# A change to a kernel

A Trainium2 kernel in raw Bass. Each change is traced through the code before it is run; then its result is given, and at the end why.

## The inputs

From the reference program:

~~~python
D_MODEL = 1024
BATCH = 1
SEQ = 256
DEPTH = 1
MIX_WIDTH = D_MODEL
MLSTM_WIDTH = MIX_WIDTH // 2
MLSTM_HEADS = 4
MLSTM_HEAD_DIM = MLSTM_WIDTH // MLSTM_HEADS
MLSTM_CHUNK = 128
MLSTM_M_INIT = -1e30
HYENA_WIDTH = MIX_WIDTH - MLSTM_WIDTH
HYENA_GROUPS = 4
HYENA_GROUP_DIM = HYENA_WIDTH // HYENA_GROUPS
HYENA_ORDER = 2
HYENA_DIRS = 2
HYENA_BANDS = 16
HYENA_EMB_DIM = 1 + 2 * HYENA_BANDS
HYENA_FILTER_HIDDEN = 64
HYENA_WINDOW_SHIFT = 0.05
HYENA_SLOW_DECAY = -math.log(1e-2) / 1.5
HYENA_FAST_DECAY = -math.log(1e-2) / 0.3
SHORT_CONV = 3
N_GATE_COLS = 4 * MLSTM_HEADS
PROJ_COLS = 4 * MLSTM_WIDTH + N_GATE_COLS + (HYENA_ORDER + 1) * HYENA_WIDTH
N_EXPERTS = 16
EC_CAPACITY_FACTOR = 2
EXPERT_FF = 2 * D_MODEL
RMS_EPS = 1e-6
DEPTH_2 = 2
CTX_LEN = 256
GRID_W = 64
HEAD_DIM = 64
NA_HEADS = 6
NA_WIN_ROWS = 8
NA_WIN_COLS = 16
GLA_HEADS = 4
GLA_DK = 32
GLA_DV = 64
GLA_RANK = 16
GLA_GATE_NORM = 16.0
GLA_CHUNK = 64
GQA_Q_HEADS = 6
GQA_KV_HEADS = 2
Q_BLOCK = 128
def setup_inputs(seed=0):
    out = dict(first_inputs(seed))
    for name, value in second_inputs(seed + 1).items():
        if name != "x":
            out[name + "_2"] = value
    return out
def setup_inputs(seed=0):
    import zlib
    import numpy as np
    out = dict(_drawn_inputs(seed))
    spreads = {}
    factors = {'g_mix': 4.938,
     'conv_qk_b': 23.071,
     'mlstm_norm_g': 8.0,
     'hy_freq': 3.54,
     'hyena_norm_g': 5.263,
     'g_ffn': 3.836,
     'g_final': 3.102,
     'ctx_2': 4.089,
     'b_ada_2': 5.517,
     'na_rpb_2': 64.0,
     'gla_wa2_2': 6.03,
     'gla_ba_2': 57.158,
     'gla_norm_w_2': 8.0,
     'gqa_qnorm_w_2': 8.0,
     'gqa_knorm_w_2': 8.0}
    for name, (base, spread) in spreads.items():
        noise = np.random.default_rng([zlib.crc32(name.encode()), seed]).standard_normal(out[name].shape)
        drawn = base * np.exp(spread * noise) if base else spread * noise
        out[name] = jnp.asarray(drawn.astype(out[name].dtype))
    for name, factor in factors.items():
        out[name] = (out[name] * factor).astype(out[name].dtype)
    return out
~~~

## The kernel

This version passes the check below. Parts that the changes do not touch are left out, as marked.

~~~python
from contextlib import ExitStack
import concourse.bass as bass
from concourse import mybir
import numpy as np
ALU = mybir.AluOpType
ACT = mybir.ActivationFunctionType
AX = mybir.AxisListType
F32 = mybir.dt.float32
P = 128
D = 1024
KD = D // P
T = 256
TT = T // P
W = 512
H = 4
NG = 16
NE = 16
CAP = 2 * T // NE
FF = 2 * D
EPS = 1e-6
LN_EPS = 1e-5
NEG = -1e30
SLOT = 4096
RING = 4
ALPHA = 4.0 ** 0.25
NB = 8
TWO_PI = [6.28125, 8117 / 2 ** 22]
# ... lines 28 to 33 left out
COLS = COLS1 + [("c2", 16)] + [(f"{n}_{l}", w) for l in range(2) for n, w in COLS2]
def offsets(parts):
    at, out = 0, {}
    for name, width in parts:
        out[name] = (at, at + width)
        at += width
    return out, at
# ... lines 41 to 46 left out
def tables():
# ... lines 48 to 57 left out
    t["slots"] = np.tile(np.arange(CAP), (P, 1))
    s = np.arange(T, dtype=f8)
    ang = 2 * np.pi * np.outer(s, s) / (2 * T)
    def tiles(a):
        return a.reshape(TT, P, -1).transpose(1, 0, 2).reshape(P, -1)
# ... lines 63 to 82 left out
    t["neg_col"] = np.tile(np.where((c[None] >= c0[:, None]) & (c[None] < c0[:, None] + 16), 0, NEG), (2, 1))
# ... lines 84 to 86 left out
    t["rope_c"], t["rope_s"] = np.tile(np.cos(an).T, (2, 1)), np.tile(np.sin(an).T, (2, 1))
# ... lines 88 to 102 left out
def features():
    t = np.linspace(0.0, 1.0, T, dtype=np.float32)[:, None]
    w = (2.0 * np.pi * np.arange(T, dtype=np.float32)[:, None] / T).astype(np.float32)
    bands = np.linspace(1e-4, 15, 16, dtype=np.float32)[None]
    z = np.concatenate([t, np.cos(bands * w), -np.sin(bands * w)], -1)
    return np.ascontiguousarray(z.T.astype(np.float32))
def build(nc, I, out):
    ctx = ExitStack()
    with ctx:
        def sb(name, shape):
            return ctx.enter_context(nc.sbuf_tensor(name, shape, F32))
        def sem(name):
            return ctx.enter_context(nc.semaphore(name))
# ... lines 116 to 122 left out
        XC = sb("XC", [P, KD, 2 * T])
        xT = XC[:, :, 0:T]
        arena = sb("arena", [P, 28700])
        def at(start, *shape):
            n = int(np.prod(shape))
            v = arena[:, start:start + n]
            if len(shape) == 2:
                v = v.rearrange("p (a b) -> p a b", b=shape[1])
            if len(shape) == 3:
                v = v.rearrange("p (a b c) -> p a b c", b=shape[1], c=shape[2])
            return v
        def pc(name, j=0, n=1):
            a = pcol[name][0] + j
            return par[:, a:a + n]
        def tb(name):
            return tab[:, slice(*tcol[name])]
        ident, ones = tb("ident"), tb("ones")
# ... lines 140 to 143 left out
        def bc(ap, axis, *shape):
            return ap.unsqueeze(axis).to_broadcast([ap.shape[0], *shape])
        E = at(0, 4 * H, T)
        def KS(o, which, n, k=1):
            return at(((2 * o + which) * TT + n) * W, k * W)
        KR, KI = at(4096, 2 * TT, W), at(6144, 2 * TT, W)
        KB = at(8192, 2, W)
        hxp = at(9216, 12, T + 2)
        Y = at(9216, 2 * TT, W)
# ... lines 153 to 174 left out
        G = at(27640, TT, NG)
        LF, AB, LG, FI, AC, MX, EM = (at(27672 + 16 * i, TT, 2, H) for i in range(7))
        MD, MF = at(27784, TT, 2, H), at(27800, TT, 2, H)
# ... lines 178 to 198 left out
        CT = at(11264, 4, T)
# ... lines 200 to 205 left out
        def tb2(name):
            return arena[:, slice(*tcol2[name])]
# ... lines 208 to 214 left out
        U = at(2400, KD, 2 * T)
        ex = at(2400, 2, 2 * T)
        hat = at(3424, 2, 2, T)
        AT = at(4448, 8, T)
        naq, nak, nav = at(6496, 3, 2 * T), at(8032, 3, 2 * T), at(9568, 4, 384)
# ... lines 220 to 222 left out
        HID = at(6496, 22, 2 * T)
        oT = at(17760, KD, 2 * T)
        gsq, S0, grt, ktok = at(17760, 2, 2 * T), at(18784, 2, T), at(20320, 2, 2 * T), at(21344, 4, P)
        grow = at(20320, 5, P)
        WW = at(21856, 42, 64)
        la, B, og, AB2 = at(24544, 2, 2 * T), at(25568, 2, 2 * T), at(26592, 2, 2 * T), at(26592, 2, 2 * T)
        dgt = at(24544, 448)
        sarg, khat, qe = at(27616, 4, T), at(27616, 2, T), at(28128, 2, T)
        Pr, PT = at(24544, 3, 2 * T), at(26080, 2, 4, P)
        mu, rs2, sga = at(24544, 2 * T), at(25056, 2 * T), at(25568, 2, 2 * T)
        ps = [ctx.enter_context(nc.psum_tensor(f"ps{b}", [P, 512], F32)) for b in range(NB)]
# ... lines 234 to 236 left out
        def open_bank(pe, name):
            n = len(place)
            assert name not in place, name
            b, use = place[name] = (n % NB, n // NB)
            if use:
                pe.wait_ge(free[b], use)
            return ps[b]
        def close_bank(ins, name):
            ins.then_inc(full[place[name][0]], 1)
        def read_bank(eng, name):
            b, use = place[name]
            eng.wait_ge(full[b], use + 1)
            return ps[b]
        def chain(eng, own):
            said = {}
            def count(s):
                said[s.name] = said.get(s.name, 0) + 1
                return said[s.name]
            def step(ins, sem=None, frees=None):
                if frees is not None:
                    b, use = place[frees]
                    sem, value = free[b], use + 1
                else:
                    sem = sem or own
                    value = count(sem)
                ins.then_inc(sem, 1)
                eng.wait_ge(sem, value)
            def tell(sem):
                count(sem)
                eng.sem_inc(sem, 1)
# ... lines 267 to 274 left out
        pad_ready, gsq_used, gsqrt_ready = sem("pads_ready"), sem("gqa_squares_used"), sem("gqa_square_roots")
# ... lines 276 to 311 left out
        def cols(w, a, n):
            return w.rearrange("(k p) n -> p k n", p=P)[:, :, a:a + n]
        def rows(w, a, n):
            return w.rearrange("(k p) n -> p k n", p=P)[:, a:a + n, :]
# ... lines 316 to 323 left out
        UNITS = 16
        GROUPS = NE // 4
# ... lines 326 to 330 left out
        def moe_source(kind, u, i):
            e, f = 4 * i + u // 4, 512 * (u % 4)
            if kind == "down":
                return I["w_down"][0, e, f:f + 512, :].rearrange("(k p) n -> p k n", p=P)
            return I["w_" + kind][0, e].rearrange("(k p) n -> p k n", p=P)[:, :, f:f + 512]
        def moe_slot(m):
            n = n_before + m
            v = ring[:, n % RING, :]
            return (v.rearrange("p (a b) -> p a b", b=D if moe[m][0] == "down" else 512), landed[n % RING], n // RING + 1)
        stream += [("expert", None)] * (GROUPS * len(moe))
        for l in range(2):
            wi, wo = I["w_in_2"][l], I["w_out_2"][l]
            stream += [(n + str(l), cols(wi, a, w)) for n, a, w in
                       (("gl_qkv", 1152, 512), ("gl_g", 1664, 288), ("ga_q", 1952, 384), ("ga_kv", 2336, 256),
                        ("na_q", 0, 384), ("na_k", 384, 384), ("na_v", 768, 384))]
            stream += [(f"wo{j}{l}", cols(wo, 512 * j, 512)) for j in range(2)]
            stream += [(f"fi{j}{l}", I["w_ffn_in_2"][l].rearrange("(k p) (h n) -> p k h n", p=P, h=2)[:, :, :, 256 * j:256 * j + 256])
                       for j in range(11)]
            stream += [(f"fo{m}{l}", I["w_ffn_out_2"][l].rearrange("(k p) n -> p k n", p=P)[:, :, P * m:P * m + P]) for m in range(KD)]
        STREAMS = [[0, 1], [0]]
        RUNS = [[0, 1], [2]]
        LEVELS = [256, 128, 64, 32, 16, 8, 4, 2, 1]
# ... lines 353 to 358 left out
        def slot(n, src):
            a = src.shape[1]
            b = int(np.prod(src.shape[2:]))
            return ring[:, n % RING, 0:a * b].rearrange("p (a b) -> p a b", b=b)
# ... lines 363 to 365 left out
        def ada_steps(tiles, rows, turn):
            at_step = [0]
            def take_steps(count=1):
                for _ in range(count):
                    i = at_step[0]
                    at_step[0] += 1
                    assert i <= len(tiles)
                    if i < len(tiles):
                        rows(*tiles[i])
                    if i:
                        turn(*tiles[i - 1])
            return take_steps
        def pe_second(pe, take, release, release_with):
            mm, tr = nc.tensor.matmul, nc.tensor.transpose
            for l in range(2):
                L = str(l)
                nq = (2 - l) * T
                def fm(name, w, c, n, width=P, src=U, kt=KD, modulated=None):
                    b = open_bank(pe, name + L)
                    for k in range(kt):
                        if modulated is not None:
                            pe.wait_ge(u_ready, KD * modulated + k + 1)
                        m = mm(b[0:width, 0:n], w[:, k, c:c + width], src[:, k, 0:n], start=(k == 0), stop=(k == kt - 1))
                    close_bank(m, name + L)
                def tm(name, w, c, width, t, b, o):
                    for k in range(KD):
                        m = mm(b[:, o:o + width], U[:, k, P * t:P * t + P], w[:, k, c:c + width], start=(k == 0), stop=(k == KD - 1))
                    return m
                w = take("gl_qkv" + L)
                fm("gl_q", w, 0, nq, modulated=2 * l)
                fm("gl_k", w, P, 2 * T)
                for t in range(0, 4, 2):
                    b = open_bank(pe, f"gl_v{t}{L}")
                    for i in range(2):
                        m = tm("gl_v", w, 2 * P, T, t + i, b, T * i)
                    close_bank(m, f"gl_v{t}{L}")
                release_with(f"gl_v2{L}")
                w = take("gl_g" + L)
                fm("gl_g0", w, 0, nq)
                fm("gl_g1", w, P, nq)
                fm("gl_lr", w, 2 * P, 2 * T, 32)
                release_with("gl_lr" + L)
                w = take("ga_q" + L)
                for c in range(3):
                    fm(f"ga_q{c}", w, P * c, nq)
                release_with("ga_q2" + L)
                w = take("ga_kv" + L)
                fm("ga_k0", w, 0, 2 * T)
                b = open_bank(pe, "ga_k1" + L)
                for i in range(2):
                    for k in range(KD):
                        m = mm(b[64 * i:64 * i + 64, :], w[:, k, 64 * (1 - i):64 * (1 - i) + 64], U[:, k, :], start=(k == 0), stop=(k == 7))
                close_bank(m, "ga_k1" + L)
                b = open_bank(pe, "ga_v" + L)
                for t in range(4):
                    m = tm("ga_v", w, P, P, t, b, P * t)
                close_bank(m, "ga_v" + L)
                release_with("ga_v" + L)
                for n, width in (("na_q", nq), ("na_k", 2 * T)):
                    w = take(n + L)
                    for c in range(3):
                        fm(f"{n}{c}", w, P * c, width)
                    release_with(f"{n}2{L}")
                w = take("na_v" + L)
                for t in range(4):
                    b = open_bank(pe, f"na_v{t}{L}")
                    close_bank(tm("na_v", w, 0, 384, t, b, 0), f"na_v{t}{L}")
                release_with(f"na_v3{L}")
                pe.wait_ge(proj_ready, l + 1)
                pe.wait_ge(s_tab2, 48)
                for d in range(2):
                    b = open_bank(pe, f"z{d}{L}")
                    close_bank(mm(b[:], wa2[0:32, l, d, :], gllr[0:32, :], start=True, stop=True), f"z{d}{L}")
                for q, chunks in enumerate(((0, 1, 2), (3, 4))):
                    nj = nq // P if q == 0 else 4
                    b = open_bank(pe, f"gn{q}{L}")
                    for i, c in enumerate(chunks):
                        pe.wait_ge(gsq_ready, 5 * l + c + 1)
                        for j in range(nj):
                            m = mm(b[32 * j:32 * j + 32, P * i:P * i + P], halves, gsq[:, c % 2, P * j:P * j + P], start=True, stop=True)
                        if c < 2:
                            m.then_inc(gsq_used, 1)
                    close_bank(m, f"gn{q}{L}")
                for c in range(5):
                    nj = nq // P if c < 3 else 4
                    pe.wait_ge(groot_ready, 2 * l + (1 if c < 3 else 2))
                    b = open_bank(pe, f"gb{c}{L}")
                    for j in range(nj):
                        m = mm(b[:, P * j:P * j + P], spread[0:32 * nj, j, :], grow[0:32 * nj, c, :], start=True, stop=True)
                    close_bank(m, f"gb{c}{L}")
                for c in range(5):
                    pe.wait_ge(gnorm_ready, 5 * l + c + 1)
                    b = open_bank(pe, f"rot{c}{L}")
                    close_bank(mm(b[:, 0:T], tb2("rope_r"), gaq[:, c, 0:T], start=True, stop=True), f"rot{c}{L}")
                pe.wait_ge(khat_ready, l + 1)
                b = open_bank(pe, "kt" + L)
                for d in range(2):
                    for t in range(2):
                        m = tr(b[:, P * (2 * d + t):P * (2 * d + t) + P], khat[:, d, P * t:P * t + P], ident)
                close_bank(m, "kt" + L)
                pe.wait_ge(ktok_ready, l + 1)
                b = open_bank(pe, "S" + L)
                for d in range(2):
                    for t in range(2):
                        m = mm(b[:, T * d:T * d + T], ktok[:, 2 * d + t, :], glv[:, 2 + t, :], start=(t == 0), stop=(t == 1))
                close_bank(m, "S" + L)
                for si, st in enumerate(STREAMS[l]):
                    run = RUNS[l][si]
                    A, Dg = [], []
                    for h in range(4):
                        A.append(open_bank(pe, f"ga{h}{st}{L}"))
                        Dg.append(open_bank(pe, f"gd{h}{st}{L}"))
                    for n, m_ in enumerate(LEVELS):
                        if m_ > 1:
                            pe.wait_ge(lev_ready, 8 * run + n + 1)
                        pairs = []
# ... lines 482 to 492 left out
                        for i, (s0, t0, q, p0, c0) in enumerate(pairs):
                            for h in range(4):
                                hp = slice(32 * h, 32 * h + 32)
                                if m_ > 1:
                                    kh, qh = hat[hp, n % 2, 0, s0:s0 + q], hat[hp, n % 2, 1, t0:t0 + q]
# ... lines 498 to 529 left out
                def scores(n):
                    kind, h, qt = units[n]
                    b = open_bank(pe, f"sc{n}{L}")
                    hp = slice(64 * (h % 2), 64 * (h % 2) + 64)
                    keys = slice(0, 2 * T) if qt < 2 else slice(T, 2 * T)
                    q, k = (naq[hp, h // 2], nak[hp, h // 2]) if kind == "na" else \
                           (gaq[hp, h // 2], gaq[hp, 3 + (h // 3 != h % 2)])
                    biased = kind == "na" and qt < 2
# ... lines 538 to 543 left out
                def turn(n):
                    kind, h, qt = units[n]
                    pe.wait_ge(pn_ready, NU0 * l + n + 1)
                    b = open_bank(pe, f"pt{n}{L}")
                    for k in range(4 if qt < 2 else 2):
                        m = tr(b[:, P * k:P * k + P], Pr[:, n % 3, P * k:P * k + P], ident)
                    close_bank(m, f"pt{n}{L}")
                def values(n):
                    kind, h, qt = units[n]
                    kts = range(4) if qt < 2 else range(2, 4)
                    pe.wait_ge(pt_ready, NU0 * l + n + 1)
                    b = open_bank(pe, f"ov{n}{L}")
                    hp = slice(64 * (h % 2), 64 * (h % 2) + 64)
                    for i, k in enumerate(kts):
                        v = nav[:, k, 64 * h:64 * h + 64] if kind == "na" else gav[:, k, 64 * (h // 3):64 * (h // 3) + 64]
                        m = mm(b[hp, 0:P], v, PT[:, n % 2, i, :], start=(i == 0), stop=(i == len(kts) - 1))
                    close_bank(m, f"ov{n}{L}")
# ... lines 561 to 571 left out
                def mean(r, k):
                    pe.wait_ge(res_ready, KD * (2 * l + r) + k + 1)
                    name = f"lm{r}{L}"
                    b = ps[place[name][0]] if k else open_bank(pe, name)
                    m = mm(b[:, 0:nq], ones, XC[:, k, 0:nq], start=(k == 0), stop=(k == KD - 1))
                    if k == KD - 1:
                        close_bank(m, name)
                def variance(r):
                    b = open_bank(pe, f"lv{r}{L}")
                    for k in range(KD):
                        pe.wait_ge(csq_ready, KD * (2 * l + r) + k + 1)
                        m = mm(b[:, 0:nq], ones, U[:, k, 0:nq], start=(k == 0), stop=(k == KD - 1))
                    close_bank(m, f"lv{r}{L}")
# ... lines 585 to 611 left out
        def _(pe):
            mm = nc.tensor.matmul
            taken = [0]
            def take(name):
                n = taken[0]
                assert stream[n][0] == name, (stream[n][0], name)
                taken[0] += 1
                pe.wait_ge(landed[n % RING], landing[n])
                return slot(n, stream[n][1])
            def release(ins):
                ins.then_inc(drained, 1)
                freed.append((drained, 1 + sum(s is drained for s, _ in freed)))
            def release_with(name):
                b, use = place[name]
                freed.append((full[b], use + 1))
            def fmajor(name, w, j, src, n=256, ktiles=KD):
                b = open_bank(pe, name)
                for i in range(2):
                    for k in range(ktiles):
                        m = mm(b[:, T * i:T * i + T], w[:, k, P * (j + i):P * (j + i) + P], src[:, k, :],
                               start=(k == 0), stop=(k == ktiles - 1))
                close_bank(m, name)
                return m
            def ada_rows(name, j):
                if j == 0 and name == "ada":
                    pe.wait_ge(c_ready, 1)
                if j == 0 and name == "ada0_":
                    pe.wait_ge(c2_ready, 1)
                w = take(f"{name}{j}")
                b = open_bank(pe, f"row_{name}{j}")
                for k in range(KD):
                    g = k % 4
                    m = mm(b[32 * g:32 * g + 32, :], cpad[:, k, :], w[:, k, :], start=(k < 4), stop=(k >= 4))
                close_bank(m, f"row_{name}{j}")
                release_with(f"row_{name}{j}")
            turned = [0]
            def ada_turn(name, j):
                n = 1 if name == "ada" else 2
                turned[0] += 1
                pe.wait_ge(row_ready, turned[0])
                b = open_bank(pe, f"col_{name}{j}")
                for i in range(4):
                    m = mm(b[:, n * i:n * i + n], stages[name][:, j % 2, P * i:P * i + P], tb("pick")[:, 0:n], start=True, stop=True)
                close_bank(m, f"col_{name}{j}")
# ... lines 656 to 691 left out
            def sums(name, src, count):
                pe.wait_ge(sq_ready, count)
                b = open_bank(pe, name)
                for k in range(KD):
                    m = mm(b[:, 0:T], ones, src[:, k, :], start=(k == 0), stop=(k == KD - 1))
                close_bank(m, name)
# ... lines 698 to 854 left out
                def arrive(kind, u):
                    v, s, uses = moe_slot(moe.index((kind, u)))
                    pe.wait_ge(s, i * (16 * len(moe) // RING) + 16 * uses)
                    return v
                def gate_up(u):
                    j = u // 4
                    pe.wait_ge(hid_done, i * UNITS + (u + 1))
                    for kind, bank, done in (("gate", 0, gate_done), ("up", 2, up_done)):
                        w = arrive(kind, u)
                        for k in range(KD):
                            for c in range(4):
                                m = mm(ps[bank + u % 2][32 * c:32 * c + 32, 0:P], xcur[:, k, CAP * j:CAP * j + CAP],
                                       w[:, k, P * c:P * c + P], start=(k == 0), stop=(k == KD - 1))
                        m.then_inc(done, 1)
# ... lines 869 to 899 left out
            def a(out_, in_, f, **kw):
                return nc.scalar.activation(out_, in_, f, **kw)
            def a_rows(name, j):
                b = read_bank(act, f"row_{name}{j}")
                if j >= 2:
                    read_bank(act, f"col_{name}{j - 2}")
                step(a(stages[name][:, j % 2, :], b[:], ACT.Copy), frees=f"row_{name}{j}")
                tell(row_ready)
# ... lines 908 to 927 left out
            def root(name, out_, n, k):
                read_bank(act, name)
                step(a(out_, ps[place[name][0]][:, 0:n], ACT.Sqrt, scale=1.0 / D, bias=tb("eps")), frees=name)
                tell(root_ready)
# ... lines 932 to 985 left out
        def act_moe(act, step, tell, ada2):
            a = nc.scalar.activation
            def root(name):
                b = read_bank(act, name)
                step(a(rs, b[:, 0:T], ACT.Sqrt, scale=1.0 / D, bias=tb("eps")), frees=name)
                tell(root_ready)
# ... lines 992 to 1010 left out
                def silu(u):
                    act.wait_ge(gate_done, i * UNITS + (u + 1))
                    a(sg[:, u % 2, :], ps[u % 2][:, 0:P], ACT.Silu).then_inc(sg_ready, 1)
# ... lines 1014 to 1019 left out
            root("ssf")
        def modulated(dve, step, tell, gain, scale, shift, k, src):
            v = nc.vector
            tt, ts, stt = v.tensor_tensor, v.tensor_scalar, v.scalar_tensor_tensor
# ... lines 1024 to 1037 left out
            def turned(name, j):
                b = read_bank(dve, f"col_{name}{j}")
                if name == "ada":
                    step(tt(mod[:, 4 * j:4 * j + 4], b[:, 0:4], pc("b_ada", 4 * j, 4), ALU.add), frees=f"col_{name}{j}")
                else:
                    l = int(name[3])
                    step(tt(mod2early[:, l, 4 * j:4 * j + 4, :], b[:, 0:8].rearrange("p (j s) -> p j s", s=2),
                            bc(pc(f"b_ada_{l}", 4 * j, 4), 2, 4, 2), ALU.add), frees=f"col_{name}{j}")
# ... lines 1046 to 1099 left out
            def conv(dst, src, wname, bname, m, n):
                step(ts(dst, src[:, 0:T], pc(wname, m), pc(bname, m), ALU.mult, ALU.add))
                for j in (1, 2):
                    step(stt(out=dst, in0=src[:, j:j + T], scalar=pc(wname, n * j + m), in1=dst, op0=ALU.mult, op1=ALU.add))
# ... lines 1104 to 1127 left out
            def diagonals(src):
                for t in range(TT):
                    d8 = T1[:, 1024 * t:1024 * t + 1024].rearrange("p (j x) -> p j x", j=8)
                    s8 = src[:, t].rearrange("p d h -> p (d h)")
                    step(tt(d8, bc(ident, 1, 8, P), bc(s8, 2, 8, P), ALU.mult))
                tell(diag_ready)
# ... lines 1134 to 1252 left out
        def dve_moe(dve, step, tell, ada2):
# ... lines 1254 to 1268 left out
            for j in range(TT):
                for g in range(4):
                    name = f"aff{j}{g}"
                    R = read_bank(dve, name)[:].rearrange("p (e t) -> p e t", e=4)
# ... lines 1273 to 1292 left out
            with dve.Fori(0, GROUPS) as i:
                v.tensor_copy(xcur, xs[:, :, bass.ts(i, P)]).then_inc(xcur_ready, 1)
                for u in range(UNITS):
                    dve.wait_ge(sg_ready, i * UNITS + (u + 1))
# ... lines 1297 to 1301 left out
                for r in range(4):
                    dve.wait_ge(comb_done, i * 4 + (r + 1))
                    for x in range(2):
                        m = 2 * r + x
                        ins = stt(out=xT[:, m, :], in0=ps[7][:, T * x:T * x + T], scalar=mod[:, 40 + m:41 + m], in1=xT[:, m, :],
                                  op0=ALU.mult, op1=ALU.add)
                    ins.then_inc(comb_free, 1)
# ... lines 1309 to 1312 left out
            step(v.tensor_copy(mod2s, mod2early))
            step(ts(A2, mod2s[:, 0, 8:16, :], 1.0, None, ALU.add))
            step(v.tensor_copy(B2, mod2s[:, 0, 0:8, :]))
            for j in range(KD):
                step(stt(out=xT[:, j, :], in0=xT[:, j, :], scalar=pc("g_final", j), in1=rs, op0=ALU.mult, op1=ALU.mult), x3_ready)
        def act_second(act, step, tell):
            a = nc.scalar.activation
            def evac(name, dst, f=ACT.Copy, n=None, width=P, **kw):
                b = read_bank(act, name)
                src = b[0:width, 0:n] if n else b[:]
                if len(dst.shape) == 3:
                    src = src.rearrange("p (a b) -> p a b", a=dst.shape[1])
                step(a(dst, src, f, **kw), frees=name)
            def modulate(k, streams):
                for s in range(streams):
                    r = slice(T * s, T * s + T)
                    step(a(U[:, k, r], XC[:, k, r], ACT.Identity, scale=A2[:, k, s:s + 1], bias=B2[:, k, s:s + 1]))
                tell(u_ready)
            act.wait_ge(s_x, 32)
# ... lines 1332 to 1334 left out
            for l in range(2):
                L = str(l)
                nq = (2 - l) * T
                evac("gl_q" + L, glq[:, 0:nq], n=nq, scale=32 ** -0.5)
                evac("gl_k" + L, glk)
                for t in range(0, 4, 2):
                    evac(f"gl_v{t}{L}", glv[:, t:t + 2, :])
                for c in range(2):
                    evac(f"gl_g{c}{L}", glg[:, c, 0:nq], ACT.Silu, n=nq)
                evac("gl_lr" + L, gllr[0:32, :], n=2 * T, width=32)
                for c in range(3):
                    evac(f"ga_q{c}{L}", gaq[:, c, 0:nq], n=nq)
                for c in range(2):
                    evac(f"ga_k{c}{L}", gaq[:, 3 + c, :])
                evac("ga_v" + L, gav)
                for c in range(3):
                    evac(f"na_q{c}{L}", naq[:, c, 0:nq], n=nq, scale=0.125)
                for c in range(3):
                    evac(f"na_k{c}{L}", nak[:, c, :])
                for t in range(4):
                    evac(f"na_v{t}{L}", nav[:, t, :], n=384)
                tell(proj_ready)
                for d in range(2):
                    evac(f"z{d}{L}", la[:, d, :], ACT.Identity, bias=pc("gla_ba_" + L, d))
                tell(zb_ready)
                def square(c):
                    n = nq if c < 3 else 2 * T
                    step(a(gsq[:, c % 2, 0:n], gaq[:, c, 0:n], ACT.Square), gsq_ready)
                square(0)
                square(1)
                for c in range(5):
                    if c < 2:
                        act.wait_ge(gsq_used, 2 * l + c + 1)
                        square(c + 2)
                    if c == 2:
                        read_bank(act, "gn0" + L)
                        square(4)
                for q, (c, n) in enumerate(((0, 3), (3, 2))):
                    np_ = 32 * (nq // P) if q == 0 else P
                    b = read_bank(act, f"gn{q}{L}")
                    step(a(grow[0:np_, c:c + n, :], b[0:np_, 0:P * n].rearrange("p (c t) -> p c t", c=n), ACT.Sqrt,
                           scale=1 / 64, bias=tb("eps")[0:np_]), frees=f"gn{q}{L}")
                    tell(gsqrt_ready)
                act.wait_ge(abs_ready, l + 1)
                step(a(AB2, AB2, ACT.Exp, scale=-1.0))
                step(a(AB2, AB2, ACT.Ln, bias=1.0), log_ready)
                act.wait_ge(sarg_ready, l + 1)
                step(a(sarg, sarg, ACT.Exp), sexp_ready)
                evac("kt" + L, ktok)
                tell(ktok_ready)
                for si, st in enumerate(STREAMS[l]):
                    run = RUNS[l][si]
                    for n in range(8):
                        act.wait_ge(lev_arg, 8 * run + n + 1)
                        step(a(ex[:, n % 2, :], ex[:, n % 2, :], ACT.Exp), lev_exp)
                    if run:
                        act.wait_ge(og_ready, run)
                    for h in range(4):
                        evac(f"ga{h}{st}{L}", AT[:, 2 * h:2 * h + 2, :])
                        tell(atc_ready)
                act.wait_ge(og_ready, RUNS[l][-1] + 1)
# ... lines 1396 to 1398 left out
                for c in range(2):
                    evac(f"gls{c}{L}", grt[:, c, 0:nq], ACT.Sqrt, n=nq, scale=1 / 64, bias=tb("eps"))
                tell(oroot_ready)
                units = UNITS2[l]
                nu = len(units)
                def soft(n):
                    kind, h, qt = units[n]
                    nk = 2 * T if qt < 2 else T
                    act.wait_ge(nm_ready, NU0 * l + n + 1)
                    b = read_bank(act, f"sc{n}{L}")
                    step(a(Pr[:, n % 3, 0:nk], b[:, 0:nk], ACT.Exp, scale=1.0 if kind == "na" else 0.125,
                           bias=nm[:, n % 4:n % 4 + 1], accum_out=sm[:, n % 4:n % 4 + 1]), frees=f"sc{n}{L}")
                    tell(pe_ready)
                for n in range(2):
# ... lines 1413 to 1420 left out
                def norm_roots(r):
                    evac(f"lm{r}{L}", mu[:, 0:nq], n=nq, scale=1.0 / D)
                    tell(mu_ready)
                    n = 2 * l + r
                    for k in range(KD):
                        act.wait_ge(cen_ready, KD * n + k + 1)
                        step(a(U[:, k, 0:nq], XC[:, k, 0:nq], ACT.Square), csq_ready)
                    evac(f"lv{r}{L}", rs2[:, 0:nq], ACT.Sqrt, n=nq, scale=1.0 / D, bias=tb("ln_eps"))
                    tell(lroot_ready)
                    if n < 3:
# ... lines 1431 to 1434 left out
                for j in range(22):
                    if j >= 2:
                        act.wait_ge(hj_ready, 22 * l + j - 1)
                    evac(f"fa{j}_{L}", sga[:, j % 2, 0:nq], ACT.Silu, n=nq)
                    tell(sga_ready)
                norm_roots(1)
        def dve_second(dve, step, tell):
            v = nc.vector
            tt, ts, stt = v.tensor_tensor, v.tensor_scalar, v.scalar_tensor_tensor
            dve.wait_ge(s_x, 32)
            for l in range(2):
                L = str(l)
                nq = (2 - l) * T
                mod2 = mod2s[:, l]
                if l == 0:
                    for k in range(KD):
                        dve.wait_ge(u_ready, k + 1)
                        step(ts(XC[:, k, :], XC[:, k, :], ALPHA, None, ALU.mult))
                dve.wait_ge(zb_ready, l + 1)
                dve.wait_ge(s_tab2, 48)
                step(stt(out=AB2, in0=la, scalar=-1.0, in1=la, op0=ALU.mult, op1=ALU.max), abs_ready)
                for q, (c, n) in enumerate(((0, 3), (3, 2))):
                    np_ = 32 * (nq // P) if q == 0 else P
                    dve.wait_ge(gsqrt_ready, 2 * l + q + 1)
                    step(v.reciprocal(grow[0:np_, c:c + n, :], grow[0:np_, c:c + n, :]), groot_ready)
                for c in range(5):
                    n = nq if c < 3 else 2 * T
                    b = read_bank(dve, f"gb{c}{L}")
                    w = pc(("qnorm_" if c < 3 else "knorm_") + L)
                    step(stt(out=gaq[:, c, 0:n], in0=gaq[:, c, 0:n], scalar=w, in1=b[:, 0:n], op0=ALU.mult, op1=ALU.mult), frees=f"gb{c}{L}")
                    tell(gnorm_ready)
                for c in range(5):
                    b = read_bank(dve, f"rot{c}{L}")
                    step(tt(rtmp, b[:, 0:T], tb2("rope_s"), ALU.mult), frees=f"rot{c}{L}")
                    x = gaq[:, c, 0:T]
                    step(tt(x, x, tb2("rope_c"), ALU.mult))
                    step(tt(x, x, rtmp, ALU.add))
                tell(rope_ready)
                dve.wait_ge(log_ready, l + 1)
                step(stt(out=la, in0=la, scalar=0.0, in1=AB2, op0=ALU.min, op1=ALU.subtract))
                step(ts(la, la, 1 / 16, None, ALU.mult))
                for d in range(2):
                    for s in range(2):
                        r = slice(T * s, T * s + T)
                        o, i = B[:, d, r], la[:, d, r]
                        if d:
                            o, i = o[:, ::-1], i[:, ::-1]
                        step(v.tensor_tensor_scan(o, ones[:, 0:1].to_broadcast([P, T]), i, 0.0, ALU.mult, ALU.add))
                for d in range(2):
                    last = B[:, d, 2 * T - 1:2 * T] if d == 0 else B[:, d, T:T + 1]
                    step(tt(sarg[:, d, :], last.to_broadcast([P, T]), B[:, d, T:2 * T], ALU.subtract))
                    step(v.tensor_copy(sarg[:, 2 + d, :], B[:, d, 0:T]))
                tell(sarg_ready)
                dve.wait_ge(sexp_ready, l + 1)
                step(tt(khat, khat, bc(glk[:, T:2 * T], 1, 2, T), ALU.mult), khat_ready)
                step(tt(qe, qe, bc(glq[:, 0:T], 1, 2, T), ALU.mult), qe_ready)
                b = read_bank(dve, "S" + L)
                step(tt(S0, b[:].rearrange("p (d x) -> p d x", d=2), bc(tb2("gla_bd"), 1, 2, T), ALU.mult), frees="S" + L)
                for si, st in enumerate(STREAMS[l]):
                    run = RUNS[l][si]
                    b0, b1 = B[:, 0, T * st:T * st + T], B[:, 1, T * st:T * st + T]
                    def args(n):
                        m = LEVELS[n]
                        h = m // 2
                        c, d, ek, eq = (x.rearrange("p (n m) -> p n m", m=m) for x in (b0, b1, ex[:, n % 2, 0:T], ex[:, n % 2, T:2 * T]))
                        mid0, mid1 = (bc(x, 2, T // m, h) for x in (c[:, :, h - 1], d[:, :, h]))
                        step(tt(ek[:, :, 0:h], mid0, c[:, :, 0:h], ALU.subtract))
                        step(tt(ek[:, :, h:m], mid1, d[:, :, h:m], ALU.subtract))
                        step(tt(eq[:, :, 0:h], d[:, :, 0:h], mid1, ALU.subtract))
                        step(tt(eq[:, :, h:m], c[:, :, h:m], mid0, ALU.subtract), lev_arg)
                    for n in range(8):
                        if n >= 2:
                            dve.wait_ge(lev_ready, 8 * run + n - 1)
                        args(n)
                    for h in range(4):
# ... lines 1510 to 1516 left out
                        for j in range(4):
                            q = slice(32 * j, 32 * j + 32)
                            both = at(4448 + 2 * T * h + 32 * j, 2, T + P)[q, :, 0:32]
                            step(v.tensor_copy(both, lr[q]))
# ... lines 1521 to 1530 left out
                for c in range(2):
                    r, o = grt[:, c, 0:nq], og[:, c, 0:nq]
                    step(v.reciprocal(r, r))
                    step(stt(out=o, in0=o, scalar=pc("gla_norm_" + L), in1=r, op0=ALU.mult, op1=ALU.mult))
                    step(tt(oT[:, 3 + c, 0:nq], o, glg[:, c, 0:nq], ALU.mult))
                units = UNITS2[l]
                nu = len(units)
                def largest(n):
                    kind, h, qt = units[n]
                    nk = 2 * T if qt < 2 else T
                    b = read_bank(dve, f"sc{n}{L}")
                    m = nm[:, n % 4:n % 4 + 1]
                    step(v.tensor_reduce(m, b[:, 0:nk], AX.X, ALU.max))
                    step(ts(m, m, -1.0 if kind == "na" else -0.125, None, ALU.mult), nm_ready)
                def output(n):
                    kind, h, qt = units[n]
                    b = read_bank(dve, f"ov{n}{L}")
                    hp = slice(64 * (h % 2), 64 * (h % 2) + 64)
                    step(v.tensor_copy(oT[hp, (0 if kind == "na" else 5) + h // 2, P * qt:P * qt + P], b[hp, 0:P]), frees=f"ov{n}{L}")
                def normed(n):
                    nk = 2 * T if units[n][2] < 2 else T
                    dve.wait_ge(pe_ready, NU0 * l + n + 1)
                    s_ = sm[:, n % 4:n % 4 + 1]
                    step(v.reciprocal(s_, s_))
                    step(ts(Pr[:, n % 3, 0:nk], Pr[:, n % 3, 0:nk], s_, None, ALU.mult), pn_ready)
                largest(0)
                largest(1)
# ... lines 1558 to 1568 left out
                def residual(name, gate):
                    for m in range(KD):
                        b = read_bank(dve, f"{name}{m}_{L}")
                        for s in range(nq // T):
                            r = slice(T * s, T * s + T)
                            step(stt(out=XC[:, m, r], in0=b[:, r], scalar=mod2[:, gate + m, s:s + 1], in1=XC[:, m, r], op0=ALU.mult, op1=ALU.add),
                                 frees=f"{name}{m}_{L}" if s == nq // T - 1 else None)
                        tell(res_ready)
# ... lines 1577 to 1639 left out
        def _(act):
            step, tell = chain(act, act_own)
            act_moe(act, step, tell, act_mixers(act, step, tell))
            act_second(act, step, tell)
        @block.vector
        def _(dve):
            step, tell = chain(dve, dve_own)
            dve_moe(dve, step, tell, dve_mixers(dve, step, tell))
            dve_second(dve, step, tell)
        @block.gpsimd
        def _(pool):
            step, tell = chain(pool, pool_own)
            pool_mixers(pool, step, tell)
            pool_second(pool, step, tell)
        @block.sync
        def _(sp):
# ... lines 1656 to 1662 left out
            def load(n):
                if n >= RING:
                    sp.wait_ge(*freed[n - RING])
                sp.dma_start(slot(n, stream[n][1]), stream[n][1]).then_inc(landed[n % RING], 16)
            for n in range(RING):
                load(n)
            sp.dma_start(bv, I["b_v"].to_broadcast([P, W])).then_inc(s_row, 16)
            sp.dma_start(bg, I["b_gates"].to_broadcast([P, NG])).then_inc(s_row, 16)
            sp.dma_start(wg, cols(w_in, 4 * W, NG)).then_inc(s_row, 16)
            sp.dma_start(wr, cols(I["w_router"][0], 0, NE)).then_inc(s_row, 16)
            for n in range(RING, n_before):
                load(n)
            def load_moe(m, i, ahead=0):
                v, s, _ = moe_slot(m)
                kind, u = moe[m - RING]
                before = (m < RING)
                if ahead or not before:
                    sp.wait_ge(moe_done[kind], i * UNITS + (u + 1))
                sp.dma_start(v, moe_source(*moe[m], i + ahead)).then_inc(s, 16)
# ... lines 1682 to 1716 left out
_DIRECT = ["w_ada", "w_in", "w_out", "hy_w1", "hy_w2", "hy_w3", "hy_deltas", "w_router", "w_gate", "w_up", "w_down",
           "w_ada_2", "w_in_2", "w_out_2", "w_ffn_in_2", "w_ffn_out_2"]
def kernel_arrays(inputs):
    a = {n: np.ascontiguousarray(inputs[n]) for n in _DIRECT}
    def c(x, reps=1):
        x = np.tile(np.asarray(x).reshape(-1), reps)
        return x.reshape(-1, P).T
# ... lines 1724 to 1748 left out
def kernel(**inputs):
    import concourse.bacc as bacc
    from concourse.bass_utils import run_bass_kernel_spmd
    nc = bacc.Bacc("TRN2", target_bir_lowering=False, num_devices=1)
    arrays = kernel_arrays(inputs)
    aps = {n: nc.dram_tensor(f"in_{n}", a.shape, mybir.dt.from_np(a.dtype), kind="ExternalInput").ap()
           for n, a in arrays.items()}
    out = nc.dram_tensor("out", (D, T), F32, kind="ExternalOutput").ap()
    build(nc, aps, out)
    r = run_bass_kernel_spmd(nc, [{f"in_{n}": a for n, a in arrays.items()}], core_ids=[0])
    return np.ascontiguousarray(r.results[0]["out"].T)[None]
~~~

## The check

Each version is built for the chip and then run in the instruction-level simulator with its race detector on. The run must end, and the outputs must be finite and agree with the reference within bounds. A version can fail by a data race, a semaphore race, a deadlock, NaN or inf, wrong values, a read of memory that it has not written, or a refusal by the build. The simulator fills memory that was never written with NaN and refuses most reads of bytes that still belong to an earlier tile.

## Change 1, to the kernel above

~~~diff
--- before.py
+++ after.py
@@ -421,21 +421,15 @@
                     m = tm("ga_v", w, P, P, t, b, P * t)
                 close_bank(m, "ga_v" + L)
                 release_with("ga_v" + L)
-                for n, width in (("na_q", nq), ("na_k", 2 * T)):
-                    w = take(n + L)
-                    for c in range(3):
-                        fm(f"{n}{c}", w, P * c, width)
-                    release_with(f"{n}2{L}")
-                w = take("na_v" + L)
-                for t in range(4):
-                    b = open_bank(pe, f"na_v{t}{L}")
-                    close_bank(tm("na_v", w, 0, 384, t, b, 0), f"na_v{t}{L}")
-                release_with(f"na_v3{L}")
-                pe.wait_ge(proj_ready, l + 1)
+                pe.wait_ge(proj_ready, 2 * l + 1)
                 pe.wait_ge(s_tab2, 48)
                 for d in range(2):
                     b = open_bank(pe, f"z{d}{L}")
                     close_bank(mm(b[:], wa2[0:32, l, d, :], gllr[0:32, :], start=True, stop=True), f"z{d}{L}")
+                w = take("na_q" + L)
+                for c in range(3):
+                    fm(f"na_q{c}", w, P * c, nq)
+                release_with("na_q2" + L)
                 for q, chunks in enumerate(((0, 1, 2), (3, 4))):
                     nj = nq // P if q == 0 else 4
                     b = open_bank(pe, f"gn{q}{L}")
@@ -446,6 +440,9 @@
                         if c < 2:
                             m.then_inc(gsq_used, 1)
                     close_bank(m, f"gn{q}{L}")
+                w = take("na_k" + L)
+                for c in range(2):
+                    fm(f"na_k{c}", w, P * c, 2 * T)
                 for c in range(5):
                     nj = nq // P if c < 3 else 4
                     pe.wait_ge(groot_ready, 2 * l + (1 if c < 3 else 2))
@@ -453,22 +450,34 @@
                     for j in range(nj):
                         m = mm(b[:, P * j:P * j + P], spread[0:32 * nj, j, :], grow[0:32 * nj, c, :], start=True, stop=True)
                     close_bank(m, f"gb{c}{L}")
+                fm("na_k2", w, 2 * P, 2 * T)
+                release_with("na_k2" + L)
                 for c in range(5):
                     pe.wait_ge(gnorm_ready, 5 * l + c + 1)
                     b = open_bank(pe, f"rot{c}{L}")
                     close_bank(mm(b[:, 0:T], tb2("rope_r"), gaq[:, c, 0:T], start=True, stop=True), f"rot{c}{L}")
+                w = take("na_v" + L)
+                def na_values(t):
+                    b = open_bank(pe, f"na_v{t}{L}")
+                    close_bank(tm("na_v", w, 0, 384, t, b, 0), f"na_v{t}{L}")
+                na_values(0)
+                na_values(1)
                 pe.wait_ge(khat_ready, l + 1)
                 b = open_bank(pe, "kt" + L)
                 for d in range(2):
                     for t in range(2):
                         m = tr(b[:, P * (2 * d + t):P * (2 * d + t) + P], khat[:, d, P * t:P * t + P], ident)
                 close_bank(m, "kt" + L)
+                na_values(2)
                 pe.wait_ge(ktok_ready, l + 1)
                 b = open_bank(pe, "S" + L)
                 for d in range(2):
                     for t in range(2):
                         m = mm(b[:, T * d:T * d + T], ktok[:, 2 * d + t, :], glv[:, 2 + t, :], start=(t == 0), stop=(t == 1))
                 close_bank(m, "S" + L)
+                na_values(3)
+                release_with(f"na_v3{L}")
+                pe.wait_ge(proj_ready, 2 * l + 2)
                 for si, st in enumerate(STREAMS[l]):
                     run = RUNS[l][si]
                     A, Dg = [], []
@@ -1342,18 +1351,12 @@
                 for c in range(2):
                     evac(f"gl_g{c}{L}", glg[:, c, 0:nq], ACT.Silu, n=nq)
                 evac("gl_lr" + L, gllr[0:32, :], n=2 * T, width=32)
+                tell(proj_ready)
                 for c in range(3):
                     evac(f"ga_q{c}{L}", gaq[:, c, 0:nq], n=nq)
                 for c in range(2):
                     evac(f"ga_k{c}{L}", gaq[:, 3 + c, :])
                 evac("ga_v" + L, gav)
-                for c in range(3):
-                    evac(f"na_q{c}{L}", naq[:, c, 0:nq], n=nq, scale=0.125)
-                for c in range(3):
-                    evac(f"na_k{c}{L}", nak[:, c, :])
-                for t in range(4):
-                    evac(f"na_v{t}{L}", nav[:, t, :], n=384)
-                tell(proj_ready)
                 for d in range(2):
                     evac(f"z{d}{L}", la[:, d, :], ACT.Identity, bias=pc("gla_ba_" + L, d))
                 tell(zb_ready)
@@ -1362,26 +1365,34 @@
                     step(a(gsq[:, c % 2, 0:n], gaq[:, c, 0:n], ACT.Square), gsq_ready)
                 square(0)
                 square(1)
-                for c in range(5):
-                    if c < 2:
-                        act.wait_ge(gsq_used, 2 * l + c + 1)
-                        square(c + 2)
-                    if c == 2:
+                evac("na_q0" + L, naq[:, 0, 0:nq], n=nq, scale=0.125)
+                act.wait_ge(abs_ready, l + 1)
+                step(a(AB2, AB2, ACT.Exp, scale=-1.0))
+                step(a(AB2, AB2, ACT.Ln, bias=1.0), log_ready)
+                for c in (1, 2):
+                    evac(f"na_q{c}{L}", naq[:, c, 0:nq], n=nq, scale=0.125)
+                for c in range(2, 5):
+                    if c < 4:
+                        act.wait_ge(gsq_used, 2 * l + c - 1)
+                    else:
                         read_bank(act, "gn0" + L)
-                        square(4)
+                    square(c)
                 for q, (c, n) in enumerate(((0, 3), (3, 2))):
                     np_ = 32 * (nq // P) if q == 0 else P
                     b = read_bank(act, f"gn{q}{L}")
                     step(a(grow[0:np_, c:c + n, :], b[0:np_, 0:P * n].rearrange("p (c t) -> p c t", c=n), ACT.Sqrt,
                            scale=1 / 64, bias=tb("eps")[0:np_]), frees=f"gn{q}{L}")
                     tell(gsqrt_ready)
-                act.wait_ge(abs_ready, l + 1)
-                step(a(AB2, AB2, ACT.Exp, scale=-1.0))
-                step(a(AB2, AB2, ACT.Ln, bias=1.0), log_ready)
                 act.wait_ge(sarg_ready, l + 1)
                 step(a(sarg, sarg, ACT.Exp), sexp_ready)
-                evac("kt" + L, ktok)
-                tell(ktok_ready)
+                for c in range(3):
+                    evac(f"na_k{c}{L}", nak[:, c, :])
+                for t in range(4):
+                    if t == 2:
+                        evac("kt" + L, ktok)
+                        tell(ktok_ready)
+                    evac(f"na_v{t}{L}", nav[:, t, :], n=384)
+                tell(proj_ready)
                 for si, st in enumerate(STREAMS[l]):
                     run = RUNS[l][si]
                     for n in range(8):
@@ -1453,6 +1464,21 @@
                 dve.wait_ge(zb_ready, l + 1)
                 dve.wait_ge(s_tab2, 48)
                 step(stt(out=AB2, in0=la, scalar=-1.0, in1=la, op0=ALU.mult, op1=ALU.max), abs_ready)
+                dve.wait_ge(log_ready, l + 1)
+                step(stt(out=la, in0=la, scalar=0.0, in1=AB2, op0=ALU.min, op1=ALU.subtract))
+                step(ts(la, la, 1 / 16, None, ALU.mult))
+                for d in range(2):
+                    for s in range(2):
+                        r = slice(T * s, T * s + T)
+                        o, i = B[:, d, r], la[:, d, r]
+                        if d:
+                            o, i = o[:, ::-1], i[:, ::-1]
+                        step(v.tensor_tensor_scan(o, ones[:, 0:1].to_broadcast([P, T]), i, 0.0, ALU.mult, ALU.add))
+                for d in range(2):
+                    last = B[:, d, 2 * T - 1:2 * T] if d == 0 else B[:, d, T:T + 1]
+                    step(tt(sarg[:, d, :], last.to_broadcast([P, T]), B[:, d, T:2 * T], ALU.subtract))
+                    step(v.tensor_copy(sarg[:, 2 + d, :], B[:, d, 0:T]))
+                tell(sarg_ready)
                 for q, (c, n) in enumerate(((0, 3), (3, 2))):
                     np_ = 32 * (nq // P) if q == 0 else P
                     dve.wait_ge(gsqrt_ready, 2 * l + q + 1)
@@ -1470,26 +1496,12 @@
                     step(tt(x, x, tb2("rope_c"), ALU.mult))
                     step(tt(x, x, rtmp, ALU.add))
                 tell(rope_ready)
-                dve.wait_ge(log_ready, l + 1)
-                step(stt(out=la, in0=la, scalar=0.0, in1=AB2, op0=ALU.min, op1=ALU.subtract))
-                step(ts(la, la, 1 / 16, None, ALU.mult))
-                for d in range(2):
-                    for s in range(2):
-                        r = slice(T * s, T * s + T)
-                        o, i = B[:, d, r], la[:, d, r]
-                        if d:
-                            o, i = o[:, ::-1], i[:, ::-1]
-                        step(v.tensor_tensor_scan(o, ones[:, 0:1].to_broadcast([P, T]), i, 0.0, ALU.mult, ALU.add))
-                for d in range(2):
-                    last = B[:, d, 2 * T - 1:2 * T] if d == 0 else B[:, d, T:T + 1]
-                    step(tt(sarg[:, d, :], last.to_broadcast([P, T]), B[:, d, T:2 * T], ALU.subtract))
-                    step(v.tensor_copy(sarg[:, 2 + d, :], B[:, d, 0:T]))
-                tell(sarg_ready)
                 dve.wait_ge(sexp_ready, l + 1)
                 step(tt(khat, khat, bc(glk[:, T:2 * T], 1, 2, T), ALU.mult), khat_ready)
                 step(tt(qe, qe, bc(glq[:, 0:T], 1, 2, T), ALU.mult), qe_ready)
                 b = read_bank(dve, "S" + L)
                 step(tt(S0, b[:].rearrange("p (d x) -> p d x", d=2), bc(tb2("gla_bd"), 1, 2, T), ALU.mult), frees="S" + L)
+                read_bank(dve, "na_v3" + L)
                 for si, st in enumerate(STREAMS[l]):
                     run = RUNS[l][si]
                     b0, b1 = B[:, 0, T * st:T * st + T], B[:, 1, T * st:T * st + T]
~~~

### Trace

1. Hunks in the diff's order.
- PE hunk 1 moves the na_q/na_k/na_v projections out of the front and changes the wait to `proj_ready, 2 * l + 1`. na_q now follows z.
- PE hunk 2 puts na_k0 and na_k1 after gn.
- PE hunk 3 puts na_k2 after gb, na_v0/1 after rot, na_v2 after kt and na_v3 after S, and adds a wait for `2 * l + 2`.
- ACT hunk 1 moves the first `tell(proj_ready)` to after gl_lr and removes the ten na evacuations there.
- ACT hunk 2 places na_q among the squares, moves Exp/Ln of AB2 earlier, moves the na_k and na_v evacuations after the sarg Exp, and adds a second tell.
- The DVE hunks move the la/B/sarg work ahead of the grow reciprocals and add `read_bank(dve, "na_v3" + L)` before the level arguments.

2. Weight ring. `take` asserts `stream[n][0] == name`, and the stream order is gl_qkv, gl_g, ga_q, ga_kv, na_q, na_k, na_v. The new takes come in that order, and the releases are na_q2, na_k2, na_v3 in that order. Is `w` still na_k at `fm("na_k2", w, 2 * P, 2 * T)`? The gb loop binds b and m only, so it is. `na_values` uses na_v's w, and nothing rebinds it before na_v3. The load of na_v waits for ga_q's release, four back, which PE reaches first. The following wo0 waits for ga_kv's. No cycle arises.

3. proj_ready. ACT tells twice per layer: values 1, 2, then 3, 4. PE waits for 1 and 2 in l=0, and 3 and 4 in l=1. z reads `gllr[0:32, :]`; its evacuation is a step that ACT waits on before the first tell, so the data is there. Some other printed readers between the two waits: gn reads gsq behind gsq_ready; rot reads gaq behind gnorm_ready; S reads glv, evacuated before the first tell.

4. Bank rotation, counted from gl_q = 0: gl_lr 6, ga_q 7-9, ga_k 10-11, ga_v 12, z 13-14, na_q 15-17, gn 18-19, na_k0/1 20-21, gb 22-26, na_k2 27, rot 28-32, na_v0/1 33-34, kt 35, na_v2 36, S 37, na_v3 38, ga/gd 39-46. Opening i needs i-8 freed.
- z0 needs gl_g1; na_q0 needs ga_q0; gn0 needs ga_k0. ACT reaches all of these without waiting on later PE work.
- na_k1 (21) needs z0; gb1 to gb3 need na_q0 to na_q2; gb4 needs gn0; na_k2 needs gn1.
- rot0 (28) needs na_k0 and rot1 needs na_k1. ACT frees those only after `act.wait_ge(sarg_ready, l + 1)`.

5. Question: does that sarg wait close a cycle through rot? DVE now does abs, waits log_ready, then scans and tells sarg before it waits for gsqrt_ready. Log needs only abs, and abs needs only zb. ACT's Exp/Ln sits after na_q0's evacuation, and PE issues na_q0 right after z. So sarg arrives before any rot. In the old DVE order sarg followed rope, and rot0 would then have waited on itself; the moved block removes that.

6. The squares. ACT does square 0, 1, na_q0, Exp, Ln, na_q1, na_q2, then square(2). PE has issued na_q0-2 before gn0, whose c=0 and c=1 parts need only squares 0 and 1. For c=2 the wait is `2 * l + c - 1` = 1, for c=3 it is 2; in l=1, 3 and 4. These match the two gsq_used increments per layer and protect slots 0 and 1. c=4 waits for gn0's close, after c=2 was read from slot 0. PE's gn1 waits for squares 4 and 5 of the layer, which ACT reaches after gn0. No loop.

7. Tail. ACT evacuates na_k0, na_k1, na_k2, na_v0, na_v1, kt, na_v2, na_v3. PE's na_k2 follows gb, which needs DVE's groot, which needs ACT's roots already told. na_v0 and na_v1 need gb3 and gb4, freed by DVE. kt needs na_k2 freed and khat_ready; DVE gets sexp from ACT before the na_k evacuations. na_v2 (36) needs rot0, S (37) needs rot1 and ktok, na_v3 (38) needs rot2; all precede DVE's khat. ACT's kt tell precedes its wait on na_v2, and na_v2 does not need ktok. PE's wait for `2 * l + 2` follows na_v3, which ACT can evacuate. The eight ga/gd opens need 31 to 38: rot3, rot4, na_v0, na_v1, kt, na_v2, S and na_v3, each freed by ACT or DVE. DVE's S0 step frees S before it waits for na_v3. The rotation is live in both layers.

8. U's bytes. U is 2400 to 6496 and is now read by na matmuls late. ex (2400-3424), hat (3424-4448) and AT (4448-6496) lie inside it. What stops DVE's first `args(n)` from writing ex under na_v3's matmuls? `read_bank(dve, "na_v3" + L)` waits for full of that bank, incremented by na_v3's last matmul. The Trainium skill (the TensorE page) states that matmuls finish in program order, so every earlier reader of U is done. ACT's ex writes follow lev_arg; AT's evacuation follows the banks opened after na_v3. The hat writer is not printed.

9. Moved DVE/ACT block. la 24544-25568, B 25568-26592, AB2 26592-27616, sarg 27616-28640. gsq (17760-18784), grow (20320-20960) and gaq work now run while B and sarg are live. No printed buffer in that interval meets them. rtmp is defined in an unprinted line; were it over B or sarg, the rotary step would damage them. Known neighbours: nav ends at 11104 and gsq begins at 17760, while 19296-20320 and 20960-21344 are unclaimed by printed names, so room exists elsewhere, though that does not settle its place.

10. Cross-layer reuse. In l=1 la covers mu and rs2 of the previous norm, and B covers sga. ACT writes la only after z, which follows modulated U, itself after the normalised XC. naq/nak/nav overlay HID, and are now written later than before, after the down projections. sarg's old qe readers belong to layer 0's attention, well before.

11. Semaphore values in `chain`. A step that frees a bank uses `use + 1` from `place`, filled by PE's build in its new order, so consumers follow automatically. `free[b]` of a later use cannot be raised before PE has waited for the earlier one. The extra `read_bank` increments nothing. Shapes are unchanged: na_v 384 of 512 columns, na_k 512 columns, one bank each.

12. Weighing. No printed line yields a failure. The riskiest new access is the level arguments' write into U's bytes, closed by `read_bank(dve, "na_v3" + L)`; the rot0/na_k0 dependence is closed by the earlier `tell(sarg_ready)`. What remains is the unprinted place of rtmp and pool_second's waits. The forecast is a pass.

Verdict before the run: it passes the check (chance of passing: 80 in 100).

### Result

The version passed the check.

## Why change 1 passed

A near version failed with a data race:

~~~text
RaceCondition: Single-core race (core 0)
WRITE(arena) without proper synchronization with prior op READ(arena) which is PE instruction #5946, but this WRITE is only synchronized with PE instructions through #5945.
Prior Instruction I-3030 :  PE Matmult wait:S[free6]>=26 out=[dt.float32@ps6_set:[[512, 128], [1, 384]]] in=[dt.float32@ring_set+12288:[[16384, 128], [1, 384]], dt.float32@arena_set+2784:[[28700, 128], [1, 128]]] start_tensor_calc=True stop_tensor_calc=False tile_size=(128, 128) tile_position=(0, 0) 
[cut]
~~~

From that version to this one:

~~~diff
--- before.py
+++ after.py
@@ -1502,4 +1502,5 @@
                 b = read_bank(dve, "S" + L)
                 step(tt(S0, b[:].rearrange("p (d x) -> p d x", d=2), bc(tb2("gla_bd"), 1, 2, T), ALU.mult), frees="S" + L)
+                read_bank(dve, "na_v3" + L)
                 for si, st in enumerate(STREAMS[l]):
                     run = RUNS[l][si]
~~~

The easiest break is U's storage. U starts at 2400 and `ex = at(2400, 2, 2 * T)` starts at the same element, while the change moves na_v3's reads of U to after the S matmuls on PE. Without a further wait, DVE goes from reading bank S straight to `args(0)`.

The added `read_bank(dve, "na_v3" + L)` waits for the increment that `close_bank` attaches to na_v3's last matmul. The Trainium skill (the TensorE page) states that matmuls complete in program order, so every earlier read of U is finished too.

The near version lacks only that line. Its message names a matmul with a 384-column output that reads arena+2784, which is 2400 + 3·128: k = 0, t = 3, the first matmul of na_v3. PE #5945, the last one the write is ordered after, is likely S's last matmul, which `read_bank(dve, "S" + L)` covers. The message cuts off the writer. It is likely DVE's second `eq` write in `args(0)`, elements 2784 to 2912, exactly those the matmul reads.

The rule broken is the message's: a write must be ordered after an earlier read of the same bytes. In the kernel before the change, na_v3 stood ahead of z and S in PE's program, so DVE's wait on S covered it.

On a chip. No chip run of this version is shown, and a pass in the simulator leaves that open.

The trace in hindsight. The forecast was right. Step 8 decided it: it asked about exactly this overlap and closed it with the added wait, which the near run confirms is needed.

Step 9 is false in "20960-21344 are unclaimed by printed names": `grt` is `at(20320, 2, 2 * T)`, 20320 to 21344, and `oT`, 17760 to 21856, covers both ranges it calls free. Step 2 is false in "binds b and m only": the gb loop also binds c, nj and j; w is still untouched. Step 6's "which ACT reaches after gn0" holds for the fifth square only, since `square(3)` stands before ACT's wait on gn0. Step 7's "all precede DVE's khat" holds for the rot banks only, since ktok follows khat by way of kt. Neither slip makes a cycle.

Step 9 left rtmp's place open, step 8 the hat writer and step 12 pool_second's waits, all on left-out lines. The pass shows that the checker found no race there; their code remains unseen.

To carry over. When matmuls that read a buffer are moved later in PE's program, check each engine that next writes an overlay of those bytes: its wait must cover the last moved matmul, since a wait on an earlier bank such as S no longer does.
